# Rework of the side work around a two-layer DiT kernel: how the modulation vectors are built and paced, the engine for sum-of-squares, and the final normalisation tail

A Trainium2 kernel in Tile, reviewed for correctness before it was run.

## The reference

~~~python
import jax
import jax.numpy as jnp
from jax import lax
import numpy as np
D_MODEL = 1024
BATCH = 1
SEQ = 512
DEPTH = 2
CTX_LEN = 256
GRID_W = 64
HEAD_DIM = 64
NA_HEADS = 8
NA_WIDTH = NA_HEADS * HEAD_DIM
NA_KH = 8
NA_KW = 16
LRU_WIDTH = D_MODEL // 2
LRU_BLOCKS = 8
LRU_BLOCK_DIM = LRU_WIDTH // LRU_BLOCKS
LRU_C = 8.0
CONV_W = 4
SWA_Q_HEADS = 8
SWA_KV_HEADS = 2
SWA_Q_WIDTH = SWA_Q_HEADS * HEAD_DIM
SWA_KV_WIDTH = SWA_KV_HEADS * HEAD_DIM
SWA_WINDOW = 128
SWA_BLOCK = 128
ROPE_BASE = 10000.0
D_FF = 4 * D_MODEL
NORM_EPS = 1e-6
MASK_VALUE = -1e30
IN_SIZES = (NA_WIDTH, NA_WIDTH, NA_WIDTH, LRU_WIDTH, LRU_WIDTH, SWA_Q_WIDTH, SWA_KV_WIDTH, SWA_KV_WIDTH, D_MODEL, D_MODEL, D_MODEL)
IN_SPLITS = tuple(sum(IN_SIZES[:i + 1]) for i in range(len(IN_SIZES) - 1))
IN_WIDTH = sum(IN_SIZES)
BRANCH_SIZES = (NA_WIDTH, LRU_WIDTH, SWA_Q_WIDTH)
BRANCH_SPLITS = (NA_WIDTH, NA_WIDTH + LRU_WIDTH)
MIX_WIDTH = sum(BRANCH_SIZES)
kernel_name = 'hybrid_natten_rglru_swa_prefix_dit'
def rms_norm(x, g):
    xf = x.astype(jnp.float32)
    y = xf * lax.rsqrt(jnp.mean(xf * xf, axis=-1, keepdims=True) + NORM_EPS)
    return (y * g.astype(jnp.float32)).astype(x.dtype)
def modulate(h, shift, scale):
    return h * (1 + scale) + shift
def heads(t, n):
    return t.reshape(*t.shape[:-1], n, HEAD_DIM)
def axial_rope(n_tokens):
    t = jnp.arange(n_tokens, dtype=jnp.int32)
    row = (t // GRID_W).astype(jnp.float32)
    col = (t % GRID_W).astype(jnp.float32)
    n_freq = HEAD_DIM // 4
    inv_freq = ROPE_BASE ** (-jnp.arange(n_freq, dtype=jnp.float32) / n_freq)
    ang = jnp.concatenate([row[:, None] * inv_freq, col[:, None] * inv_freq], axis=-1)
    return jnp.cos(ang), jnp.sin(ang)
def apply_rope(t, cos, sin):
    tf = t.astype(jnp.float32)
    half = HEAD_DIM // 2
    t1, t2 = tf[..., :half], tf[..., half:]
    cs, sn = cos[None, :, None, :], sin[None, :, None, :]
    return jnp.concatenate([t1 * cs - t2 * sn, t2 * cs + t1 * sn], axis=-1).astype(t.dtype)
def context_attention(q, k, v, sink):
    B, T, H, d = q.shape
    G = k.shape[2]
    R = H // G
    qg = q.reshape(B, T, G, R, d)
    s = jnp.einsum('btgrd,bsgd->bgrts', qg, k, preferred_element_type=jnp.float32) * (d ** -0.5)
    if sink is not None:
        sk = jnp.broadcast_to(sink.astype(jnp.float32).reshape(1, G, R, 1, 1), (B, G, R, T, 1))
        s = jnp.concatenate([s, sk], axis=-1)
    p = jax.nn.softmax(s, axis=-1)
    if sink is not None:
        p = p[..., :-1]
    o = jnp.einsum('bgrts,bsgd->btgrd', p.astype(v.dtype), v)
    return o.reshape(B, T, H, d)
def neighbourhood_attention(q, k, v, kc, vc, rpb):
    B, S, H, d = q.shape
    rows = S // GRID_W
    kh = min(NA_KH, rows)
    kw = NA_KW
    scale = d ** -0.5
    qg = q.reshape(B, rows, GRID_W, H, d)
    kg = k.reshape(B, rows, GRID_W, H, d)
    vg = v.reshape(B, rows, GRID_W, H, d)
    col = np.arange(GRID_W)
    col_start = np.clip(col - kw // 2, 0, GRID_W - kw)
    col_idx = col_start[:, None] + np.arange(kw)[None, :]
    dc = col_idx - col[:, None] + (NA_KW - 1)
    rpb_c = rpb[:, :, dc]
    def one_row(r):
        rs = jnp.clip(r - kh // 2, 0, rows - kh)
        kn = lax.dynamic_slice_in_dim(kg, rs, kh, axis=1)[:, :, col_idx]
        vn = lax.dynamic_slice_in_dim(vg, rs, kh, axis=1)[:, :, col_idx]
        qr = lax.dynamic_index_in_dim(qg, r, axis=1, keepdims=False)
        s_loc = jnp.einsum('bwhd,biwjhd->bhwij', qr, kn, preferred_element_type=jnp.float32) * scale
        dr = rs + jnp.arange(kh) - r + (NA_KH - 1)
        bias = jnp.take(rpb_c, dr, axis=1).transpose(0, 2, 1, 3)
        s_loc = s_loc + bias.astype(jnp.float32)[None]
        s_ctx = jnp.einsum('bwhd,bchd->bhwc', qr, kc, preferred_element_type=jnp.float32) * scale
        logits = jnp.concatenate([s_loc.reshape(B, H, GRID_W, kh * kw), s_ctx], axis=-1)
        p = jax.nn.softmax(logits, axis=-1)
        p_loc = p[..., :kh * kw].reshape(B, H, GRID_W, kh, kw).astype(v.dtype)
        p_ctx = p[..., kh * kw:].astype(v.dtype)
        return (jnp.einsum('bhwij,biwjhd->bwhd', p_loc, vn)
                + jnp.einsum('bhwc,bchd->bwhd', p_ctx, vc))
    out = lax.map(one_row, jnp.arange(rows))
    return out.transpose(1, 0, 2, 3, 4).reshape(B, S, H, d)
def sliding_window_attention(q, k, v, kc, vc, sink):
    B, S, H, d = q.shape
    G = k.shape[2]
    R = H // G
    blk = SWA_BLOCK
    nb = S // blk
    qb = q.reshape(B, nb, blk, G, R, d)
    def band(t):
        tp = jnp.pad(t, ((0, 0), (blk, blk), (0, 0), (0, 0))).reshape(B, nb + 2, blk, G, d)
        return jnp.concatenate([tp[:, :-2], tp[:, 1:-1], tp[:, 2:]], axis=2)
    kb, vb = band(k), band(v)
    qpos = np.arange(blk)[:, None]
    kpos = np.arange(3 * blk)[None, :] - blk
    kabs = np.arange(nb)[:, None] * blk + kpos
    valid = ((np.abs(kpos - qpos) <= SWA_WINDOW)[None]
             & ((kabs >= 0) & (kabs < S))[:, None, :])
    scale = d ** -0.5
    s_loc = jnp.einsum('bnqgrd,bnkgd->bngrqk', qb, kb, preferred_element_type=jnp.float32) * scale
    s_loc = jnp.where(valid[None, :, None, None], s_loc, MASK_VALUE)
    s_ctx = jnp.einsum('bnqgrd,bcgd->bngrqc', qb, kc, preferred_element_type=jnp.float32) * scale
    sk = jnp.broadcast_to(sink.astype(jnp.float32).reshape(1, 1, G, R, 1, 1), (B, nb, G, R, blk, 1))
    p = jax.nn.softmax(jnp.concatenate([s_loc, s_ctx, sk], axis=-1), axis=-1)
    n_loc = 3 * blk
    p_loc = p[..., :n_loc].astype(v.dtype)
    p_ctx = p[..., n_loc:-1].astype(v.dtype)
    o = (jnp.einsum('bngrqk,bnkgd->bnqgrd', p_loc, vb)
         + jnp.einsum('bngrqc,bcgd->bnqgrd', p_ctx, vc))
    return o.reshape(B, S, H, d)
def centred_dwconv(x, w, b):
    T = x.shape[1]
    left = CONV_W // 2
    right = CONV_W - 1 - left
    xp = jnp.pad(x, ((0, 0), (left, right), (0, 0)))
    y = xp[:, 0:T] * w[0]
    for i in range(1, CONV_W):
        y = y + xp[:, i:i + T] * w[i]
    return y + b
def block_diag_linear(x, w, b):
    xb = x.reshape(*x.shape[:-1], LRU_BLOCKS, LRU_BLOCK_DIM)
    y = jnp.einsum('...nc,ncd->...nd', xb, w)
    return y.reshape(x.shape) + b
def rglru_coeffs(u, w_a, b_a, w_x, b_x, lam):
    r = jax.nn.sigmoid(block_diag_linear(u, w_a, b_a).astype(jnp.float32))
    i = jax.nn.sigmoid(block_diag_linear(u, w_x, b_x).astype(jnp.float32))
    log_a = -LRU_C * r * jax.nn.softplus(-lam.astype(jnp.float32))
    a = jnp.exp(log_a)
    mult = jnp.sqrt(-jnp.expm1(2.0 * log_a))
    return a, mult * i * u.astype(jnp.float32)
def linear_scan(a, b, h0, reverse):
    if reverse:
        a, b = jnp.flip(a, axis=1), jnp.flip(b, axis=1)
    b = b.at[:, 0].add(a[:, 0] * h0)
    def combine(l, r):
        return l[0] * r[0], r[0] * l[1] + r[1]
    _, h = lax.associative_scan(combine, (a, b), axis=1)
    return jnp.flip(h, axis=1) if reverse else h
def rg_lru_bidirectional(u_lat, u_ctx, w_a, b_a, w_x, b_x, lam):
    B, _, C = u_lat.shape
    y_lat = jnp.zeros(u_lat.shape, jnp.float32)
    y_ctx = jnp.zeros(u_ctx.shape, jnp.float32)
    for d in range(2):
        rev = d == 1
        a_c, b_c = rglru_coeffs(u_ctx, w_a[d], b_a[d], w_x[d], b_x[d], lam[d])
        h_c = linear_scan(a_c, b_c, jnp.zeros((B, C), jnp.float32), rev)
        h_c_final = h_c[:, 0] if rev else h_c[:, -1]
        a_l, b_l = rglru_coeffs(u_lat, w_a[d], b_a[d], w_x[d], b_x[d], lam[d])
        h_l = linear_scan(a_l, b_l, h_c_final, rev)
        y_lat = y_lat + h_l
        y_ctx = y_ctx + h_c
    return y_lat, y_ctx
def merge_branches(ys, gates, w_branch, w_out):
    w_parts = jnp.split(w_branch, BRANCH_SPLITS, axis=0)
    m = jax.nn.sigmoid(gates[0]) * (ys[0] @ w_parts[0])
    for y, g, w in zip(ys[1:], gates[1:], w_parts[1:]):
        m = m + jax.nn.sigmoid(g) * (y @ w)
    return m @ w_out
def sq_relu_mlp(h, w1, w2):
    return jnp.square(jax.nn.relu(h @ w1)) @ w2
def setup_inputs(seed: int = 0) -> dict:
    key = jax.random.key(seed)
    ks = jax.random.split(key, 24)
    f32 = jnp.float32
    L = DEPTH
    def nrm(k, shape, s):
        return s * jax.random.normal(k, shape, f32)
    u = jax.random.uniform(ks[16], (L, 2, LRU_WIDTH), f32, 0.9, 0.999)
    a0 = u ** (1.0 / LRU_C)
    lru_lambda = jnp.log(a0) - jnp.log1p(-a0)
    return {
        'x': nrm(ks[0], (BATCH, SEQ, D_MODEL), 1.0),
        'c': nrm(ks[1], (BATCH, D_MODEL), 1.0),
        'ctx': nrm(ks[2], (BATCH, CTX_LEN, D_MODEL), 1.0),
        'c_ctx': nrm(ks[3], (D_MODEL,), 1.0),
        'w_mod': nrm(ks[4], (L, D_MODEL, 6 * D_MODEL), 0.5 * D_MODEL ** -0.5),
        'b_mod': nrm(ks[5], (L, 6 * D_MODEL), 0.02),
        'norm1_g': 1.0 + nrm(ks[6], (L, D_MODEL), 0.05),
        'norm2_g': 1.0 + nrm(ks[7], (L, D_MODEL), 0.05),
        'w_in': nrm(ks[8], (L, D_MODEL, IN_WIDTH), D_MODEL ** -0.5),
        'na_rpb': nrm(ks[9], (L, NA_HEADS, 2 * NA_KH - 1, 2 * NA_KW - 1), 0.1),
        'conv_w': nrm(ks[10], (L, CONV_W, LRU_WIDTH), CONV_W ** -0.5),
        'conv_b': nrm(ks[11], (L, LRU_WIDTH), 0.01),
        'lru_wa': nrm(ks[12], (L, 2, LRU_BLOCKS, LRU_BLOCK_DIM, LRU_BLOCK_DIM), LRU_BLOCK_DIM ** -0.5),
        'lru_ba': nrm(ks[13], (L, 2, LRU_WIDTH), 0.01),
        'lru_wx': nrm(ks[14], (L, 2, LRU_BLOCKS, LRU_BLOCK_DIM, LRU_BLOCK_DIM), LRU_BLOCK_DIM ** -0.5),
        'lru_bx': nrm(ks[15], (L, 2, LRU_WIDTH), 0.01),
        'lru_lambda': lru_lambda,
        'swa_sink': nrm(ks[17], (L, SWA_Q_HEADS), 0.5),
        'w_branch': nrm(ks[18], (L, MIX_WIDTH, D_MODEL), NA_WIDTH ** -0.5),
        'w_out': nrm(ks[19], (L, D_MODEL, D_MODEL), D_MODEL ** -0.5),
        'w_ff1': nrm(ks[20], (L, D_MODEL, D_FF), D_MODEL ** -0.5),
        'w_ff2': nrm(ks[21], (L, D_FF, D_MODEL), D_FF ** -0.5),
        'final_g': 1.0 + nrm(ks[22], (D_MODEL,), 0.05),
    }
def reference(x, c, ctx, c_ctx, w_mod, b_mod, norm1_g, norm2_g, w_in, na_rpb, conv_w, conv_b,
              lru_wa, lru_ba, lru_wx, lru_bx, lru_lambda, swa_sink, w_branch, w_out, w_ff1, w_ff2, final_g):
    dt = x.dtype
    B, S, _ = x.shape
    rope_cos, rope_sin = axial_rope(S)
    cond_lat = jax.nn.silu(c)[:, None, :]
    cond_ctx = jax.nn.silu(c_ctx)[None, None, :]
    xc = ctx
    for l in range(DEPTH):
        update_ctx = l < DEPTH - 1
        mod_l = jnp.split(cond_lat @ w_mod[l] + b_mod[l], 6, axis=-1)
        mod_c = jnp.split(cond_ctx @ w_mod[l] + b_mod[l], 6, axis=-1)
        h = modulate(rms_norm(x, norm1_g[l]), mod_l[0], mod_l[1])
        hc = modulate(rms_norm(xc, norm1_g[l]), mod_c[0], mod_c[1])
        qa, ka, va, xb, gb, qs, ks, vs, ga, gr, gs = jnp.split(h @ w_in[l], IN_SPLITS, axis=-1)
        qac, kac, vac, xbc, gbc, qsc, ksc, vsc, gac, grc, gsc = jnp.split(hc @ w_in[l], IN_SPLITS, axis=-1)
        kac_h, vac_h = heads(kac, NA_HEADS), heads(vac, NA_HEADS)
        y_a = neighbourhood_attention(heads(qa, NA_HEADS), heads(ka, NA_HEADS), heads(va, NA_HEADS),
                                      kac_h, vac_h, na_rpb[l]).reshape(B, S, NA_WIDTH)
        u_lat = centred_dwconv(xb, conv_w[l], conv_b[l])
        u_ctx = centred_dwconv(xbc, conv_w[l], conv_b[l])
        r_lat, r_ctx = rg_lru_bidirectional(u_lat, u_ctx, lru_wa[l], lru_ba[l], lru_wx[l], lru_bx[l], lru_lambda[l])
        y_b = r_lat.astype(dt) * jax.nn.gelu(gb)
        ksc_h, vsc_h = heads(ksc, SWA_KV_HEADS), heads(vsc, SWA_KV_HEADS)
        qs_r = apply_rope(heads(qs, SWA_Q_HEADS), rope_cos, rope_sin)
        ks_r = apply_rope(heads(ks, SWA_KV_HEADS), rope_cos, rope_sin)
        y_c = sliding_window_attention(qs_r, ks_r, heads(vs, SWA_KV_HEADS), ksc_h, vsc_h,
                                       swa_sink[l]).reshape(B, S, SWA_Q_WIDTH)
        x = x + mod_l[2] * merge_branches((y_a, y_b, y_c), (ga, gr, gs), w_branch[l], w_out[l])
        if update_ctx:
            y_ac = context_attention(heads(qac, NA_HEADS), kac_h, vac_h, None).reshape(B, -1, NA_WIDTH)
            y_bc = r_ctx.astype(dt) * jax.nn.gelu(gbc)
            y_cc = context_attention(heads(qsc, SWA_Q_HEADS), ksc_h, vsc_h, swa_sink[l]).reshape(B, -1, SWA_Q_WIDTH)
            xc = xc + mod_c[2] * merge_branches((y_ac, y_bc, y_cc), (gac, grc, gsc), w_branch[l], w_out[l])
        h2 = modulate(rms_norm(x, norm2_g[l]), mod_l[3], mod_l[4])
        x = x + mod_l[5] * sq_relu_mlp(h2, w_ff1[l], w_ff2[l])
        if update_ctx:
            h2c = modulate(rms_norm(xc, norm2_g[l]), mod_c[3], mod_c[4])
            xc = xc + mod_c[5] * sq_relu_mlp(h2c, w_ff1[l], w_ff2[l])
    return rms_norm(x, final_g)
_drawn_inputs = setup_inputs
def setup_inputs(seed=0):
    import zlib
    import numpy as np
    out = dict(_drawn_inputs(seed))
    spreads = {}
    factors = {'na_rpb': 35.434, 'conv_b': 3.243, 'lru_ba': 64.0, 'lru_bx': 38.828, 'swa_sink': 64.0}
    for name, (base, spread) in spreads.items():
        noise = np.random.default_rng([zlib.crc32(name.encode()), seed]).standard_normal(out[name].shape)
        drawn = base * np.exp(spread * noise) if base else spread * noise
        out[name] = jnp.asarray(drawn.astype(out[name].dtype))
    for name, factor in factors.items():
        out[name] = (out[name] * factor).astype(out[name].dtype)
    return out
~~~

## The kernel before

This version passed the check below.

Parts that the change does not touch are left out, as marked.

~~~python
from collections import deque
from contextlib import ExitStack
import concourse.bass as bass
import concourse.tile as tile
from concourse import mybir
F32 = mybir.dt.float32
F32R = mybir.dt.float32r
AF = mybir.ActivationFunctionType
ALU = mybir.AluOpType
AX = mybir.AxisListType
ET = mybir.EngineType
D = 1024
S = 512
C = 256
T = S + C
L = 2
P = 128
PAD = 8
W = PAD + T
LAT = slice(PAD, PAD + S)
CTX = slice(PAD + S, W)
ALL = slice(PAD, W)
NFF = 8
WA = 4
LB = 3.436
PM1 = 1.954
MA = 2
PS = 0.75
RK = 1
POOLSS = 8
NF = 1
NG = 1
BA = ((1, 1, 1, 1), (2, 2, 0, 0))
GB = ((0, 0, 1, 3), (0, 0, 2, 6))
PS1 = 0.84
PA1 = 1.104
PSS = 7
WIDE = 7
WS = (1, 3, 5, 6)
GO = ('l00', 'g00', 'g10', 'x00', 'g01', 'g11')
RD = 2
NB = 50
WH = 12
PA = 1.789
PL = 1.398
PM = 1.106
HPS = {'gate10': 60, 'ws': -50, 'relu': 60, 'gate01': 60, 'xp': 60, 'gx': 20, 'sink1': 400}
GO = [(x[0], int(x[1]), int(x[2])) for x in GO]
EPS = 1e-6
GC0 = 0.7978845608028654
GC1 = 0.7978845608028654 * 0.044715
O_BM, O_N1, O_N2, O_CW, O_CB, O_BA, O_BX, O_LAM, O_SINK, O_FG, N_SM = 0, 48, 56, 64, 80, 84, 92, 100, 108, 116, 124
K_ID, K_SEL, K_PERM, K_MASK, K_COS, K_SIN, N_K = 0, 128, 132, 260, 644, 1156, 1668
def f(ap):
    return ap.bitcast(F32)
class GenSide:
    def __init__(self, period):
        self.period = period
        self.credit = 0.0
        self.q = deque()
# ... lines 61 to 68 left out
    def add(self, gen):
        self.q.append(gen)
class AttnSide:
    def __init__(self, period):
        self.period = period
        self.credit = 0.0
        self.q = deque()
# ... lines 76 to 81 left out
    def pv(self, u):
        if u.evac is not None:
            self.held.append(u)
            if u.evac[3] is not None:
                self.due, self.held = self.held, []
    def busy(self):
        return bool(self.q) or self.prev is not None or self.pp is not None or bool(self.due) or self.phase == 1
    def step(self):
        if self.phase == 0:
            for v in self.due:
                v.pv()
            self.due = []
            if self.prev is not None:
                self.prev.norm()
            self.cur = self.q.popleft() if self.q else None
# ... lines 97 to 108 left out
def build(tc, A, out):
    nc = tc.nc
    with ExitStack() as es:
        const = es.enter_context(tc.tile_pool(name="const", bufs=1))
        big = es.enter_context(tc.tile_pool(name="big", bufs=NB))
        whp = es.enter_context(tc.tile_pool(name="whp", bufs=WH))
        stp = es.enter_context(tc.tile_pool(name="stp", bufs=16))
        psg = es.enter_context(tc.tile_pool(name="psg", bufs=3, space=bass.MemoryType.PSUM))
        pss = es.enter_context(tc.tile_pool(name="pss", bufs=4, space=bass.MemoryType.PSUM))
        pso = es.enter_context(tc.tile_pool(name="pso", bufs=1, space=bass.MemoryType.PSUM))
        drp = es.enter_context(tc.tile_pool(name="drp", bufs=1, space=bass.MemoryType.DRAM))
        cnt = [0]
        def t3(name, dt=F32):
            cnt[0] += 1
            return big.tile([P, W], dt, tag="t3", name=f"{name}_{cnt[0]}")
        def pair(name):
            return (t3(name + "h", F32R), t3(name + "l", F32R))
        def st(name, n=8):
            cnt[0] += 1
            return stp.tile([P, 16], F32, tag="st", name=f"{name}_{cnt[0]}")
        wide = [0]
        def ps_l():
# ... lines 131 to 135 left out
            return psg.tile([P, 512], F32, tag="gl", name=f"gl_{cnt[0]}")
        def ps_c():
# ... lines 138 to 140 left out
            return psg.tile([P, 512], F32, tag="gl", name=f"gc_{cnt[0]}")
        def ps_s():
            cnt[0] += 1
            return pss.tile([P, 512], F32, tag="S", name=f"S_{cnt[0]}")
        def ps_o():
            cnt[0] += 1
            return pso.tile([P, 512], F32, tag="O", name=f"O_{cnt[0]}")
        act = nc.scalar.activation
        def hp(tag):
            return tc.high_priority(HPS[tag]) if HPS.get(tag) else ExitStack()
        V = nc.vector
# ... lines 152 to 173 left out
        def flush_deferred():
            while deferred:
                deferred.pop(0)[1]()
        def finish(side):
            while side.busy():
                side.step()
# ... lines 180 to 205 left out
        def w_tile(name, n, dt):
            return whp.tile([P, 1024], dt, tag="wh", name=f"{name}{n}")
# ... lines 208 to 235 left out
        PASSES = ((0, 0), (1, 0), (0, 1))
# ... lines 237 to 244 left out
        class Seg:
            def __init__(self, s, cols, ps):
                self.s, self.cols, self.ps = s, cols, ps
                self.n = cols.stop - cols.start
# ... lines 249 to 252 left out
        SL = Seg(0, LAT, ps_l)
        SC = Seg(1, CTX, ps_c)
        SA = Seg(0, slice(PAD, PAD + 256), ps_l)
        SB = Seg(0, slice(PAD + 256, PAD + 512), ps_c)
        def gemm1(w, c0, acts, seg, view=None):
# ... lines 258 to 264 left out
            return o
        def gemm(w, c0, acts, ctx=True, view=None):
            w_ahead()
            gl = gemm1(w, c0, acts, SL, view)
            gc = gemm1(w, c0, acts, SC) if ctx else None
            return gl, gc
        def gemm_first(ws_, acts, segs, done, seg1, order, before=None):
            n = len(acts) or 8
            seg = segs[0]
            os_ = {}
            with tc.manual_schedule(engines={ET.PE, ET.SP}) if before else ExitStack():
                for chunks, ks in order:
                    for k in ks:
                        if before and 0 in chunks:
                            before(k)
                        if before and 4 in chunks and k in (0, RK):
                            before(8 + (k > 0))
                        for i in chunks:
                            if k == 0:
                                os_[i] = ps_s()[:, 0:seg.n] if i == 3 else seg.new()
                            w = ws_(i)
                            for p_, (wi_, xi) in enumerate(PASSES):
                                mm(os_[i], w[wi_][:, k * P:(k + 1) * P], seg.nat(acts[k][xi]), start=(k == 0 and p_ == 0), stop=(k == n - 1 and p_ == 2))
                        if not before:
                            pump(seg.n * 3 * len(chunks) / 2400)
# ... lines 290 to 297 left out
        kc = const.tile([P, K_COS], F32, name="kc")
        ident = kc[:, K_ID:K_ID + P]
        perm = kc[:, K_PERM:K_PERM + P]
        mask = kc[:, K_MASK:K_MASK + 384]
        ones = const.tile([P, 1], F32, name="ones")
        nhalf = const.tile([P, 8], F32, name="nhalf")
        cc = const.tile([P, 16], F32, name="cc")
        sil = const.tile([P, 16], F32, name="sil")
        s32 = const.tile([P, 8, 32], F32, name="s32")
        sm = [const.tile([P, N_SM], F32, name=f"sm{l}") for l in range(L)]
        modT = [const.tile([P, 2, 48], F32, name=f"modT{l}") for l in range(L)]
        G1 = [const.tile([P, 2, 8], F32, name=f"G1_{l}") for l in range(L)]
        G2 = [const.tile([P, 2, 8], F32, name=f"G2_{l}") for l in range(L)]
        gt1 = [const.tile([P, 2, 8], F32, name=f"gt1_{l}") for l in range(L)]
        hb = [const.tile([P, 16], F32, name=f"hb{l}") for l in range(L)]
        sp2 = [const.tile([P, 16], F32, name=f"sp2_{l}") for l in range(L)]
        nsink = [const.tile([P, 8], F32, name=f"nsink{l}") for l in range(L)]
        silB = []
        mpart = const.tile([P, 2, 2, 48], F32, name="mpart")
        mk = [const.tile([P, 2, 2], F32, name=f"mk{k}") for k in range(8)]
        xsp = drp.tile([8, P, T], F32, name="xsp")
        nc.scalar.dma_start(cc, A["cc"])
        nc.sync.dma_start(kc[:, 0:K_PERM], A["kc"][:, 0:K_PERM])
        for l in range(L):
            nc.scalar.dma_start(sm[l], A["sm"][l])
        V.memset(ones, 1.0)
        V.memset(nhalf, -0.5)
        th = st("th")
        act(th, cc, AF.Tanh, scale=0.5)
        V.scalar_tensor_tensor(sil, th, 1.0, cc, op0=ALU.add, op1=ALU.mult)
        V.tensor_scalar(sil, sil, 0.5, None, op0=ALU.mult)
        V.memset(s32, 0.0)
        V.tensor_copy(s32[:, :, 0:2], sil.rearrange("p (k s) -> p k s", s=2))
        sel = kc[:, K_SEL:K_SEL + 2]
        def sil_rows():
            for n in range(4):
                silB.append(t3("sil"))
                ps = ps_s()
                for k in range(4):
                    c = 2 * (4 * (n % 2) + k) + n // 2
                    mm(ps[:, k * P:(k + 1) * P], sil[:, c:c + 1].to_broadcast([P, P]), ident, start=True, stop=True)
                act(silB[n][:, 0:512], ps, AF.Copy)
            silB.append(t3("junk"))
        def finish_but(side, n):
            while len(side.q) > n:
                side.step()
        def mod_chunks(l, lo, hi, ahead):
            seq = [(c, i) for c in range(lo, hi) for i in range(2)]
            raws = deque()
            def ld(n):
                if n < len(seq):
                    c, i = seq[n]
                    r = t3("mr")
                    nc.sync.dma_start(r[:, 0:512], A["w_mod"][l, c][:, i * 512:(i + 1) * 512])
                    raws.append(r)
            for n in range(ahead):
                ld(n)
            yield
            for n, (c, i) in enumerate(seq):
                r = raws.popleft()
                for s in range(2):
                    V.scalar_tensor_tensor(
                        r[:, 0:512] if s else silB[4][:, 0:512], r[:, 0:512], 1.0, silB[2 * s + i][:, 0:512], op0=ALU.mult, op1=ALU.mult, accum_out=mpart[:, i, s, c:c + 1]
                    )
                    yield
                r = None
                ld(n + ahead)
                if n % 16 == 15:
                    g = c // 8
                    cs = slice(8 * g, 8 * g + 8)
                    for s in range(2):
                        V.tensor_tensor(modT[l][:, s, cs], mpart[:, 0, s, cs], mpart[:, 1, s, cs], op=ALU.add)
                        V.tensor_tensor(modT[l][:, s, cs], modT[l][:, s, cs], sm[l][:, O_BM + 8 * g:O_BM + 8 * g + 8], op=ALU.add)
                        if g == 1:
                            V.scalar_tensor_tensor(G1[l][:, s], modT[l][:, s, cs], 1.0, sm[l][:, O_N1:O_N1 + 8], op0=ALU.add, op1=ALU.mult)
                        if g == 2:
                            V.tensor_scalar(gt1[l][:, s], modT[l][:, s, cs], 0.5, None, op0=ALU.mult)
                        if g == 4:
                            V.scalar_tensor_tensor(G2[l][:, s], modT[l][:, s, cs], 1.0, sm[l][:, O_N2:O_N2 + 8], op0=ALU.add, op1=ALU.mult)
        def smalls():
            lam, na, e, s2, acc, s_, mx = (st(x) for x in ("lam", "na", "e", "s2", "acc", "sx", "mx"))
            for l in range(L):
                V.tensor_copy(lam[:, 8 * l:8 * l + 8], sm[l][:, O_LAM:O_LAM + 8])
            V.tensor_scalar(mx, lam, -1.0, 0.0, op0=ALU.mult, op1=ALU.max)
            V.tensor_scalar(na, lam, -1.0, None, op0=ALU.mult)
            V.tensor_tensor(na, na, lam, op=ALU.min)
            act(e, na, AF.Exp)
            V.tensor_scalar(acc, e, 2.0, None, op0=ALU.add)
            V.reciprocal(acc, acc)
            V.tensor_tensor(s_, e, acc, op=ALU.mult)
            V.tensor_tensor(s2, s_, s_, op=ALU.mult)
            V.tensor_scalar(acc, s2, 1.0 / 19.0, 1.0 / 17.0, op0=ALU.mult, op1=ALU.add)
            for n in (15, 13, 11, 9, 7, 5, 3, 1):
                V.tensor_tensor(acc, acc, s2, op=ALU.mult)
                V.tensor_scalar(acc, acc, 1.0 / n, None, op0=ALU.add)
            V.tensor_tensor(acc, acc, s_, op=ALU.mult)
            V.scalar_tensor_tensor(acc, acc, 2.0, mx, op0=ALU.mult, op1=ALU.add)
            for l in range(L):
                V.tensor_scalar(sp2[l][:, 0:8], acc[:, 8 * l:8 * l + 8], 2.0, None, op0=ALU.mult)
                V.tensor_scalar(sp2[l][:, 8:16], acc[:, 8 * l:8 * l + 8], -4.0, None, op0=ALU.mult)
        class Sumsq:
            def __init__(self, pool=POOLSS):
                self.pool = pool
                self.acc = {}
                self.n = {}
            def add(self, x, seg):
                s = t3("sq")
                c = seg.cols
                a = self.acc.get(seg)
                with hp("ss"):
                    act(s[:, c], x[:, c], AF.Square)
                    if a is None:
                        self.acc[seg] = s
                    else:
                        self.n[seg] = self.n.get(seg, 1) + 1
                        (nc.gpsimd if self.n[seg] < self.pool else V).tensor_tensor(a[:, c], a[:, c], s[:, c], op=ALU.add)
        def rstd_sum(acc, seg, ps):
            nt = seg.n // P
            for i in range(nt):
                mm(ps[:, i:i + 1], acc[:, seg.cols][:, i * P:(i + 1) * P], ones, start=True, stop=True)
            v, r, y = st("v"), st("r"), st("y")
            V.tensor_scalar(v[:, 0:nt], ps[:, 0:nt], 1.0 / D, EPS, op0=ALU.mult, op1=ALU.add)
            nc.gpsimd.tensor_tensor(r[:, 0:nt], v[:, 0:nt], nhalf[:, 0:nt], op=ALU.pow)
            V.tensor_tensor(y[:, 0:nt], r[:, 0:nt], r[:, 0:nt], op=ALU.mult)
            V.scalar_tensor_tensor(y[:, 0:nt], y[:, 0:nt], -0.5, v[:, 0:nt], op0=ALU.mult, op1=ALU.mult)
            V.scalar_tensor_tensor(r[:, 0:nt], y[:, 0:nt], 1.5, r[:, 0:nt], op0=ALU.add, op1=ALU.mult)
            return r
        def rstd_row(r, seg, rb):
            for i in range(seg.n // P):
                mm(rb[:, i * P:(i + 1) * P], r[:, i:i + 1].to_broadcast([P, P]), ident, start=True, stop=True)
            return rb[:, 0:seg.n]
        def rstd(acc, seg):
            return rstd_row(rstd_sum(acc, seg, ps_s()), seg, ps_s())
        def normed(hs, k, x, rb, G, sh, seg, pad):
            c = seg.cols
            if len(hs) == k:
                hs.append(pair("h"))
            h, lo = hs[k]
            tmp = t3("nt")
            with hp("nm"):
                V.scalar_tensor_tensor(tmp[:, c], x[:, c], G, rb, op0=ALU.mult, op1=ALU.mult)
                act(h[:, c], tmp[:, c], AF.Identity, bias=sh)
                V.scalar_tensor_tensor(lo[:, c], tmp[:, c], sh, f(h[:, c]), op0=ALU.add, op1=ALU.subtract)
                if pad:
                    act(h[:, 0:PAD], f(h[:, S:S + PAD]), AF.Copy)
                    V.tensor_copy(lo[:, 0:PAD], f(lo[:, S:S + PAD]))
        def split(dst, x, c):
            act(dst[0][:, c], x[:, c], AF.Copy)
            V.tensor_tensor(dst[1][:, c], x[:, c], f(dst[0][:, c]), op=ALU.subtract)
        HALF = (slice(0, 64), slice(64, 128))
        class Unit:
            def __init__(self, heads, nkeys, evac=None, sink=None):
                self.heads = heads
                self.nk = nkeys
                self.evac = evac
                self.sink = sink
            def qk(self):
                self.S, self.T = [], []
                for h in self.heads:
                    qs, qc = h["q"]
                    self.S.append(ps_s())
                    self.T.append(ps_s()[:, 0:256] if self.nk > 512 else None)
                    o = 0
                    for kc_, n in h["keys"]:
                        if kc_ is None:
                            ends = lambda t: t[:, LAT].rearrange("p (a c) -> p a c", a=4)[:, 0::3]
                            rk, rl = ends(h["kk"]), ends(h["kl"])
# ... lines 465 to 511 left out
            def transpose(self):
# ... lines 513 to 517 left out
                for i, h in enumerate(self.heads):
                    pt = self.p[i]
                    act(pt[:, 0:n0], self.S[i][:, 0:n0], AF.Copy)
                    if self.T[i] is not None:
                        act(pt[:, 512:640], self.T[i], AF.Copy)
                    h["pt"] = pt
            def pv(self):
                if self.evac is None:
                    return
                hh, get_o, oc, done = self.evac
                o = get_o()
                nt = self.nk // P
                for j in range(nt):
                    for h in hh:
                        half = HALF[h["half"]]
                        vt, vc = h["v"][j]
                        mm(
                            o[half, oc:oc + P],
                            vt[:, vc:vc + 64],
# ... lines 537 to 539 left out
                            tile_position=(0, 64 * h["half"]),
                            skip_group_check=True,
                        )
                if done is not None:
                    done(o)
        class OTile:
            def __init__(self):
                self.t = None
            def __call__(self):
                if self.t is None:
                    self.t = ps_o()
                return self.t
# ... lines 552 to 554 left out
        for _ in range(36):
            mm(o, z[:, 0:P], z[:, 0:512], start=True, stop=True)
        z = o = None
        def load_x(l, k, t):
            nc.sync.dma_start(t[:, ALL], A["xc"][k] if l == 0 else xsp[k])
        x = []
        for k in range(8):
            t = t3("x")
            nc.sync.dma_start(t[:, LAT], A["xc"][k][:, 0:S])
            x.append(t)
        x0 = x
        hs0 = hs = []
        ss0 = ss = Sumsq(0)
        for k in range(8):
            ss.add(x[k], SL)
        rbl = t3("rb")
        b0v = sm[0][:, O_BM:O_BM + 16].rearrange("p (c k) -> p c k", c=2)
        wms = {}
        rows = {}
        def wm_load(k):
            if k < 8:
                wms[k] = [t3("wm") for _ in range(4)]
                for i in range(4):
                    nc.sync.dma_start(wms[k][i][:, 0:512], A["w_mod0"][k][:, i * 512:(i + 1) * 512])
        def mod0(k):
            wm = wms.pop(k)
            ps = ps_s()
            for kk in range(8):
                c = kk % 4
                mm(ps[32 * c:32 * c + 32, 0:256], s32[:, kk], wm[kk // 2][:, kk % 2 * 256:(kk % 2 + 1) * 256], start=(kk < 4), stop=(kk >= 4), tile_position=(0, 32 * c), skip_group_check=True)
            row = t3("row")
            act(row[:, 0:256], ps[:, 0:256], AF.Copy)
            rows[k] = row
        def mod1(k):
            row = rows.pop(k)
            pk = ps_s()[:, 0:4]
            for c in range(2):
                mm(pk[:, 2 * c:2 * c + 2], row[:, c * P:(c + 1) * P], sel, start=True, stop=True)
            V.tensor_tensor(mk[k], pk.rearrange("p (c s) -> p c s", c=2), b0v[:, :, k:k + 1].to_broadcast([P, 2, 2]), op=ALU.add)
            V.scalar_tensor_tensor(mk[k][:, 1], mk[k][:, 1], 1.0, sm[0][:, O_N1 + k:O_N1 + k + 1].to_broadcast([P, 2]), op0=ALU.add, op1=ALU.mult)
            if k:
                normed0(k)
        def normed0(k, rb=None):
            normed(hs0, k, x0[k], rbl[:, LAT] if rb is None else rb, mk[k][:, 1, 0:1], mk[k][:, 0, 0:1], SL, True)
        def start(k):
            if k == 0:
# ... lines 601 to 604 left out
                wm_load(2)
                with tc.manual_schedule(engines={ET.Activation, ET.DVE}):
                    mod0(0)
                    mod1(0)
                    r = rstd_sum(ss0.acc[SL], SL, ps_l())
                    w_split(0)
                    mod0(1)
                    rb = rstd_row(r, SL, ps_s())
                    act(rbl[:, LAT], rb, AF.Copy)
                    normed0(0, rb)
                    w_split(1)
                    mod1(1)
# ... lines 617 to 644 left out
        for l in range(L):
            full = l == 0
            CA = ALL if full else LAT
            nseg = 2 if full else 1
            FS = (SL, SC)[:nseg]
            HS = (SL, SC) if full else (SA, SB)
# ... lines 651 to 670 left out
            KK = [t3("KK", F32R) for _ in range(2)]
            KL = [t3("KL", F32R) for _ in range(2)]
# ... lines 673 to 739 left out
            QT = {}
            def q_part(t, seg, ps):
                if t not in QT:
                    QT[t] = [t3("Q", F32R) for _ in range(2)]
                Q = QT[t]
# ... lines 745 to 758 left out
                later(1.0, prep_q)
            def first_done(i, seg, ps):
                if i == 0:
                    if seg is SL:
# ... lines 763 to 835 left out
            def na_tile(t):
# ... lines 837 to 840 left out
                Q = [t3("Q", F32R) for _ in range(2)]
# ... lines 842 to 876 left out
            KK = KL = vs = None
# ... lines 878 to 992 left out
            def add_sink(gts):
                def sink_(j, pl, pc):
                    tt = gts.pop(0)
                    with hp("sink%d" % l):
                        V.scalar_tensor_tensor(tt[:, LAT], tt[:, LAT], 1.0, pl, op0=ALU.add, op1=ALU.mult)
                        if full:
# ... lines 999 to 1004 left out
            for jp in range(4):
# ... lines 1006 to 1009 left out
                for n, e, d in GO:
                    if n == "g":
                        if d == len(gts):
                            gts.append([t3("tau") for _ in range(2)])
                        lru_gate(jp, lw, uu, e, d, gts[d])
                    if n == "l":
# ... lines 1016 to 1024 left out
                if jp == 0:
                    flush_deferred()
                    finish(attn)
                    if WIDE & 1:
                        wide[0] = 1
                for ja in range(sum(BA[l][:jp]), sum(BA[l][:jp + 1])):
                    gg = [t3("ga") for _ in range(2)]
                    for jj in range(2):
                        gate(("wi", l, 26 + 2 * ja + jj), gg[jj])
                    branch(ya, 0, ja, add_sink(gg))
                    if ja == 3:
                        ya = None
                for j in range(sum(GB[l][:jp]), sum(GB[l][:jp + 1])):
                    gb.append(t3("gb"))
                    gate(("wi", l, 34 + j), gb[-1])
            finish(lru)
            if l == 0:
                sil_rows()
                misc.period = PM
                for lo, hi in ((16, 24), (24, 40), (40, 48)):
                    misc.add(mod_chunks(0, lo, hi, MA))
            mhl = []
            for jp in range(4):
                for j in range(2 * jp, 2 * jp + 2):
                    if j >= sum(GB[l]):
                        gb.append(t3("gb"))
                        gate(("wi", l, 34 + j), gb[-1])
                sk = add_sink(gb)
                def sink2(j, pl, pc):
                    sk(j, pl, pc)
                    d = pair("mm")
                    split(d, m[j], CA)
                    mhl.append(d)
                branch(yb, 1, jp, sink2)
            yb = h = m = None
            finish_but(misc, 2)
            wide[0] = 1 if WIDE & 2 else 0
            x = []
            ss = Sumsq()
            for j in range(8):
                t = t3("x")
                load_x(l, j, t)
                x.append(t)
            def x_add(j, seg, ps, gcol):
                c = seg.cols
                with hp("xa"):
                    V.scalar_tensor_tensor(x[j][:, c], ps, gcol, x[j][:, c], op0=ALU.mult, op1=ALU.add)
            for j in range(4):
                w = w_get("wo", l, j)
                w_ahead()
                for seg in HS:
                    x_add(j, seg, gemm1(w, 0, mhl, seg), gt1[l][:, seg.s, j:j + 1])
                    ss.add(x[j], seg)
            held = [w_get("wo", l, j) for j in range(4, 8)]
            w_ahead()
            h2 = []
            def n2(seg, k, rb):
                normed(h2, k, x[k], rb, G2[l][:, seg.s, k:k + 1], modT[l][:, seg.s, 24 + k:25 + k], seg, False)
            for n, seg in enumerate(HS):
                for j in range(4, 8):
                    x_add(j, seg, gemm1(held[j - 4], 0, mhl, seg), gt1[l][:, seg.s, j:j + 1])
                    ss.add(x[j], seg)
                    if n:
                        finish_but(misc, 1)
                        for k in (2 * j - 8, 2 * j - 7):
                            n2(HS[0], k, rb)
                if n == 0:
                    rb = rstd(ss.acc[seg], seg)
            def second(ss=ss):
                rb = rstd(ss.acc[HS[1]], HS[1])
                for k in range(8):
                    n2(HS[1], k, rb)
            later(LB if full else LB / 2, second)
            held = mhl = rb = None
            wide[0] = 1 if WIDE & 4 else 0
            af = {}
            ss = Sumsq()
            def relu2(r, ps_, seg):
                act(r[:, seg.cols], ps_, AF.Relu)
            def relu2_end(r, d, c):
                V.tensor_tensor(r[:, c], r[:, c], r[:, c], op=ALU.mult)
                split(d, r, c)
            for fb in range(NFF + 1):
                if fb < NFF:
                    lst = [pair("a") for _ in range(4)]
                    af[fb] = lst
                    if fb == 0:
                        rs_ = [t3("r") for _ in range(4)]
                        def mlp_done(i, seg, ps):
                            with hp("relu"):
                                relu2(rs_[i], ps, seg)
                            if seg is HS[0] and i < 3:
                                return
                            for n in range(4) if seg is HS[0] else (i,):
                                relu2_end(rs_[n], lst[n], seg.cols)
                        got = [w_get("w1", l, i) for i in range(4)]
                        w_ahead()
                        gemm_first(got.__getitem__, h2, HS, mlp_done, range(4), [(range(4), range(8))])
                        got = None
                        rs_ = None
                        if l + 1 < L:
                            finish(misc)
                            misc.period = PM1
                            misc.add(mod_chunks(l + 1, 0, 48, 6))
                    else:
                        for i in range(4):
                            w = w_get("w1", l, 4 * fb + i)
                            w_ahead()
                            r = t3("r")
                            for seg in FS:
                                relu2(r, gemm1(w, 0, h2, seg), seg)
                            relu2_end(r, lst[i], CA)
                if fb > 0:
                    if fb == NFF:
                        wide[0] = 1 if WIDE & 8 else 0
                    a = af.pop(fb - 1)
                    if fb == NFF:
                        h2 = None
                        finish(misc)
                        silB.clear()
                    held = {}
                    order = [(jp, seg, (jj,)) for jp in range(4) for jj in range(2) for seg in FS]
                    if fb == NFF:
                        order = [(jp, seg, (0, 1)) for seg in HS for jp in range(4)]
                        hs = []
                        def n1(seg, k, rb, x=x, hs=hs, l=l):
                            if l + 1 < L:
                                normed(hs, k, x[k], rb, G1[l + 1][:, seg.s, k:k + 1], modT[l + 1][:, seg.s, k:k + 1], seg, seg.s == 0)
                                return
                            if k % 2 == 0:
                                fin.append(t3("out"))
                            o = fin[-1]
                            i = k % 2
                            V.scalar_tensor_tensor(o[:, i * 256:(i + 1) * 256], x[k][:, seg.cols], sm[0][:, O_FG + k:O_FG + k + 1], rb, op0=ALU.mult, op1=ALU.mult)
                            if i:
                                q0 = seg.cols.start - PAD
                                nc.sync.dma_start(out[k - 1:k + 1, :, q0:q0 + 256].rearrange("k p n -> p k n"), o[:, 0:512].rearrange("p (k n) -> p k n", k=2))
                        fin = []
                        def second(ss=ss, n1=n1, seg=HS[1]):
                            rb = rstd(ss.acc[seg], seg)
                            for k in range(8):
                                n1(seg, k, rb)
                    for jp, seg, jjs in order:
                        if jp not in held:
                            held[jp] = w_get("w2", l, fb - 1, jp)
                            w_ahead()
                        for jj in jjs:
                            j = 2 * jp + jj
                            x_add(j, seg, gemm1(held[jp], jj * 512, a, seg), modT[l][:, seg.s, 40 + j:41 + j])
                            if fb == NFF:
                                ss.add(x[j], seg)
                                if seg is HS[1]:
                                    n1(HS[0], j, rb)
                        if fb == NFF and jp == 3 and seg is HS[0]:
                            rb = rstd(ss.acc[seg], seg)
                    if fb == NFF and full:
                        for j in range(8):
                            nc.sync.dma_start(xsp[j], x[j][:, ALL])
                    a = held = None
            if full:
                later(LB, second)
            else:
                second()
def layouts(np, i):
    f4 = np.float32
    def cols(w, n):
        l, k, c = w.shape
        return np.ascontiguousarray(w.reshape(l, k // P, P, c // P, P).transpose(0, 3, 2, 1, 4)).reshape(l, c // P, P, n)
    def blocks(w, nb):
        l, k, c = w.shape
        v = w.reshape(l, nb, k // nb // P, P, c // P // 2, 2, P)
        return np.ascontiguousarray(v.transpose(0, 1, 4, 3, 5, 2, 6)).reshape(l, nb, c // P // 2, P, 1024)
    def per_p(a):
        return a.reshape(*a.shape[:-1], a.shape[-1] // P, P)
    d = {}
    xt = np.concatenate([i["x"][0], i["ctx"][0]], axis=0)
    d["xc"] = np.ascontiguousarray(xt.T).reshape(8, P, T)
    cc = np.stack([i["c"][0], i["c_ctx"]], axis=0)
    d["cc"] = np.ascontiguousarray(cc.reshape(2, 8, P).transpose(2, 1, 0)).reshape(P, 16)
    d["w_mod"] = np.ascontiguousarray(i["w_mod"].transpose(0, 2, 1)).reshape(L, 48, P, D)
    d["w_mod0"] = np.ascontiguousarray(i["w_mod"][0, :, 0:2048].reshape(8, P, 2, 8, P).transpose(3, 1, 0, 2, 4)).reshape(8, P, 2048)
    d["w_in"] = cols(i["w_in"], 1024)
    d["w_branch"] = blocks(i["w_branch"], 3)
    d["w_out"] = cols(i["w_out"], 1024)
    d["w_ff1"] = cols(i["w_ff1"], 1024)
    d["w_ff2"] = blocks(i["w_ff2"], NFF)
    lw = np.zeros((L, 4, 2, 64, 2, 2, 2, 64), f4)
    for ax, nm in enumerate(("lru_wa", "lru_wx")):
        lw[:, :, :, :, :, :, ax] = i[nm].reshape(L, 2, 4, 2, 64, 64).transpose(0, 2, 4, 3, 1, 5)[:, :, None]
    d["lru_w"] = lw.reshape(L, 4, P, 512)
    sm = np.zeros((L, P, N_SM), f4)
    sm[:, :, O_BM:O_BM + 48] = per_p(i["b_mod"]).transpose(0, 2, 1)
    sm[:, :, O_N1:O_N1 + 8] = per_p(i["norm1_g"]).transpose(0, 2, 1)
    sm[:, :, O_N2:O_N2 + 8] = per_p(i["norm2_g"]).transpose(0, 2, 1)
    sm[:, :, O_CW:O_CW + 16] = per_p(i["conv_w"]).transpose(0, 3, 2, 1).reshape(L, P, 16)
    sm[:, :, O_CB:O_CB + 4] = per_p(i["conv_b"]).transpose(0, 2, 1)
    for o, nm in ((O_BA, "lru_ba"), (O_BX, "lru_bx"), (O_LAM, "lru_lambda")):
        sm[:, :, o:o + 8] = per_p(i[nm]).transpose(0, 3, 1, 2).reshape(L, P, 8)
    sm[:, :, O_SINK:O_SINK + 8] = i["swa_sink"][:, None, :]
    sm[:, :, O_FG:O_FG + 8] = per_p(i["final_g"]).T[None]
    d["sm"] = sm
    q = np.arange(P)
    r, w = q // 16, q % 16
    key = np.arange(256)
    g, kr, kc = key // P, (key % P) // 16, key % 16
    neg = f4(-1e30)
    rpb = np.concatenate([i["na_rpb"].reshape(L, 8, 15 * 31), np.full((L, 8, 1), neg, f4)], axis=2)
    idx = np.full((P, 2, 256), 15 * 31, np.int64)
    kcol = g * 16 + kc
# ... lines 1234 to 1243 left out
    idx[:, 0][ok] = (dr * 31 + dc)[ok]
    d["bias"] = np.ascontiguousarray(rpb[:, :, idx.reshape(-1)].reshape(L, 8, P, 512))
    kc_ = np.zeros((P, N_K), f4)
    kc_[:, K_ID:K_ID + P] = np.eye(P, dtype=f4)
# ... lines 1248 to 1261 left out
_INS = ["xc", "cc", "w_mod0", "w_mod", "w_in", "w_branch", "w_out", "w_ff1", "w_ff2", "lru_w", "sm", "bias", "kc"]
def kernel(**inputs):
# ... lines 1264 to 1271 left out
    for name in _INS:
        a = _np.ascontiguousarray(laid[name])
        arrays[f"in_{name}_dram"] = a
        args[name] = nc.dram_tensor(f"in_{name}_dram", a.shape, _mybir.dt.from_np(a.dtype), kind="ExternalInput").ap()
    out = nc.dram_tensor("out_0_dram", (8, P, S), _mybir.dt.float32, kind="ExternalOutput").ap()
# ... lines 1277 to 1282 left out
~~~

## The change

The change takes load off PE, PSUM and GpSimd. The replicated conditioning rows for the VectorE modulation products are now loaded from a widened `cc` input and turned into SiLU by a generator on the `misc` side queue. The factor 0.5 is folded into the products, layer 1 skips context modulation chunks that nothing uses, and the last layer-0 modulation group may run on into the first MLP block. Sum-of-squares adds move to VectorE, and the last two output chunks of the final norm go through ScalarE and GpSimd so that they overlap VectorE's six.

~~~diff
--- before.py
+++ after.py
@@ -22,13 +22,12 @@
 ALL = slice(PAD, W)
 NFF = 8
 WA = 4
 LB = 3.436
-PM1 = 1.954
+PM1 = 2.35
 MA = 2
 PS = 0.75
 RK = 1
-POOLSS = 8
 NF = 1
 NG = 1
 BA = ((1, 1, 1, 1), (2, 2, 0, 0))
 GB = ((0, 0, 1, 3), (0, 0, 2, 6))
@@ -42,9 +41,10 @@
 NB = 50
 WH = 12
 PA = 1.789
 PL = 1.398
-PM = 1.106
+PM = 1.08
+PMW = 1.7
 HPS = {'gate10': 60, 'ws': -50, 'relu': 60, 'gate01': 60, 'xp': 60, 'gx': 20, 'sink1': 400}
 GO = [(x[0], int(x[1]), int(x[2])) for x in GO]
 EPS = 1e-6
 GC0 = 0.7978845608028654
@@ -315,9 +315,9 @@
         silB = []
         mpart = const.tile([P, 2, 2, 48], F32, name="mpart")
         mk = [const.tile([P, 2, 2], F32, name=f"mk{k}") for k in range(8)]
         xsp = drp.tile([8, P, T], F32, name="xsp")
-        nc.scalar.dma_start(cc, A["cc"])
+        nc.scalar.dma_start(cc, A["cc"][:, 0:16])
         nc.sync.dma_start(kc[:, 0:K_PERM], A["kc"][:, 0:K_PERM])
         for l in range(L):
             nc.scalar.dma_start(sm[l], A["sm"][l])
         V.memset(ones, 1.0)
@@ -329,21 +329,23 @@
         V.memset(s32, 0.0)
         V.tensor_copy(s32[:, :, 0:2], sil.rearrange("p (k s) -> p k s", s=2))
         sel = kc[:, K_SEL:K_SEL + 2]
         def sil_rows():
+            for n in range(5):
+                silB.append(t3("sil"))
+                if n < 4:
+                    nc.sync.dma_start(silB[n][:, 0:512], A["cc"][:, 16 + 512 * n:16 + 512 * (n + 1)])
+            yield
             for n in range(4):
-                silB.append(t3("sil"))
-                ps = ps_s()
-                for k in range(4):
-                    c = 2 * (4 * (n % 2) + k) + n // 2
-                    mm(ps[:, k * P:(k + 1) * P], sil[:, c:c + 1].to_broadcast([P, P]), ident, start=True, stop=True)
-                act(silB[n][:, 0:512], ps, AF.Copy)
-            silB.append(t3("junk"))
+                act(silB[4][:, 0:512], silB[n][:, 0:512], AF.Tanh, scale=0.5)
+                V.scalar_tensor_tensor(silB[n][:, 0:512], silB[4][:, 0:512], 1.0, silB[n][:, 0:512], op0=ALU.add, op1=ALU.mult)
+                yield
         def finish_but(side, n):
             while len(side.q) > n:
                 side.step()
         def mod_chunks(l, lo, hi, ahead):
             seq = [(c, i) for c in range(lo, hi) for i in range(2)]
+            ns = lambda c: 2 if l + 1 < L or c < 16 else 1
             raws = deque()
             def ld(n):
                 if n < len(seq):
                     c, i = seq[n]
@@ -354,19 +356,19 @@
                 ld(n)
             yield
             for n, (c, i) in enumerate(seq):
                 r = raws.popleft()
-                for s in range(2):
+                for s in range(ns(c)):
                     V.scalar_tensor_tensor(
-                        r[:, 0:512] if s else silB[4][:, 0:512], r[:, 0:512], 1.0, silB[2 * s + i][:, 0:512], op0=ALU.mult, op1=ALU.mult, accum_out=mpart[:, i, s, c:c + 1]
+                        r[:, 0:512] if s else silB[4][:, 0:512], r[:, 0:512], 0.5, silB[2 * s + i][:, 0:512], op0=ALU.mult, op1=ALU.mult, accum_out=mpart[:, i, s, c:c + 1]
                     )
                     yield
                 r = None
                 ld(n + ahead)
                 if n % 16 == 15:
                     g = c // 8
                     cs = slice(8 * g, 8 * g + 8)
-                    for s in range(2):
+                    for s in range(ns(c)):
                         V.tensor_tensor(modT[l][:, s, cs], mpart[:, 0, s, cs], mpart[:, 1, s, cs], op=ALU.add)
                         V.tensor_tensor(modT[l][:, s, cs], modT[l][:, s, cs], sm[l][:, O_BM + 8 * g:O_BM + 8 * g + 8], op=ALU.add)
                         if g == 1:
                             V.scalar_tensor_tensor(G1[l][:, s], modT[l][:, s, cs], 1.0, sm[l][:, O_N1:O_N1 + 8], op0=ALU.add, op1=ALU.mult)
@@ -395,23 +397,19 @@
             for l in range(L):
                 V.tensor_scalar(sp2[l][:, 0:8], acc[:, 8 * l:8 * l + 8], 2.0, None, op0=ALU.mult)
                 V.tensor_scalar(sp2[l][:, 8:16], acc[:, 8 * l:8 * l + 8], -4.0, None, op0=ALU.mult)
         class Sumsq:
-            def __init__(self, pool=POOLSS):
-                self.pool = pool
+            def __init__(self):
                 self.acc = {}
-                self.n = {}
             def add(self, x, seg):
                 s = t3("sq")
                 c = seg.cols
                 a = self.acc.get(seg)
-                with hp("ss"):
-                    act(s[:, c], x[:, c], AF.Square)
-                    if a is None:
-                        self.acc[seg] = s
-                    else:
-                        self.n[seg] = self.n.get(seg, 1) + 1
-                        (nc.gpsimd if self.n[seg] < self.pool else V).tensor_tensor(a[:, c], a[:, c], s[:, c], op=ALU.add)
+                act(s[:, c], x[:, c], AF.Square)
+                if a is None:
+                    self.acc[seg] = s
+                else:
+                    V.tensor_tensor(a[:, c], a[:, c], s[:, c], op=ALU.add)
         def rstd_sum(acc, seg, ps):
             nt = seg.n // P
             for i in range(nt):
                 mm(ps[:, i:i + 1], acc[:, seg.cols][:, i * P:(i + 1) * P], ones, start=True, stop=True)
@@ -563,9 +561,9 @@
             nc.sync.dma_start(t[:, LAT], A["xc"][k][:, 0:S])
             x.append(t)
         x0 = x
         hs0 = hs = []
-        ss0 = ss = Sumsq(0)
+        ss0 = ss = Sumsq()
         for k in range(8):
             ss.add(x[k], SL)
         rbl = t3("rb")
         b0v = sm[0][:, O_BM:O_BM + 16].rearrange("p (c k) -> p c k", c=2)
@@ -1038,10 +1036,10 @@
                     gb.append(t3("gb"))
                     gate(("wi", l, 34 + j), gb[-1])
             finish(lru)
             if l == 0:
-                sil_rows()
                 misc.period = PM
+                misc.add(sil_rows())
                 for lo, hi in ((16, 24), (24, 40), (40, 48)):
                     misc.add(mod_chunks(0, lo, hi, MA))
             mhl = []
             for jp in range(4):
@@ -1057,8 +1055,9 @@
                     mhl.append(d)
                 branch(yb, 1, jp, sink2)
             yb = h = m = None
             finish_but(misc, 2)
+            misc.period = PMW
             wide[0] = 1 if WIDE & 2 else 0
             x = []
             ss = Sumsq()
             for j in range(8):
@@ -1122,9 +1121,8 @@
                         gemm_first(got.__getitem__, h2, HS, mlp_done, range(4), [(range(4), range(8))])
                         got = None
                         rs_ = None
                         if l + 1 < L:
-                            finish(misc)
                             misc.period = PM1
                             misc.add(mod_chunks(l + 1, 0, 48, 6))
                     else:
                         for i in range(4):
@@ -1134,8 +1132,10 @@
                             for seg in FS:
                                 relu2(r, gemm1(w, 0, h2, seg), seg)
                             relu2_end(r, lst[i], CA)
                 if fb > 0:
+                    if fb == 1 and l + 1 < L:
+                        finish_but(misc, 1)
                     if fb == NFF:
                         wide[0] = 1 if WIDE & 8 else 0
                     a = af.pop(fb - 1)
                     if fb == NFF:
@@ -1159,11 +1159,20 @@
                             if i:
                                 q0 = seg.cols.start - PAD
                                 nc.sync.dma_start(out[k - 1:k + 1, :, q0:q0 + 256].rearrange("k p n -> p k n"), o[:, 0:512].rearrange("p (k n) -> p k n", k=2))
                         fin = []
-                        def second(ss=ss, n1=n1, seg=HS[1]):
+                        def second(ss=ss, n1=n1, seg=HS[1], x=x, l=l):
                             rb = rstd(ss.acc[seg], seg)
-                            for k in range(8):
+                            if l + 1 == L:
+                                xg = t3("xg")
+                                for i in range(2):
+                                    act(xg[:, i * 256:(i + 1) * 256], x[6 + i][:, seg.cols], AF.Copy, scale=sm[0][:, O_FG + 6 + i:O_FG + 7 + i])
+                                rbs = t3("rb")
+                                act(rbs[:, 0:256], rb, AF.Copy)
+                                for i in range(2):
+                                    nc.gpsimd.tensor_tensor(xg[:, i * 256:(i + 1) * 256], xg[:, i * 256:(i + 1) * 256], rbs[:, 0:256], op=ALU.mult)
+                                nc.scalar.dma_start(out[6:8, :, 256:512].rearrange("k p n -> p k n"), xg[:, 0:512].rearrange("p (k n) -> p k n", k=2))
+                            for k in range(8 if l + 1 < L else 6):
                                 n1(seg, k, rb)
                     for jp, seg, jjs in order:
                         if jp not in held:
                             held[jp] = w_get("w2", l, fb - 1, jp)
@@ -1199,9 +1208,9 @@
     d = {}
     xt = np.concatenate([i["x"][0], i["ctx"][0]], axis=0)
     d["xc"] = np.ascontiguousarray(xt.T).reshape(8, P, T)
     cc = np.stack([i["c"][0], i["c_ctx"]], axis=0)
-    d["cc"] = np.ascontiguousarray(cc.reshape(2, 8, P).transpose(2, 1, 0)).reshape(P, 16)
+    d["cc"] = np.concatenate([cc.reshape(2, 8, P).transpose(2, 1, 0).reshape(P, 16), np.broadcast_to(cc.reshape(1, 2 * D), (P, 2 * D))], axis=1)
     d["w_mod"] = np.ascontiguousarray(i["w_mod"].transpose(0, 2, 1)).reshape(L, 48, P, D)
     d["w_mod0"] = np.ascontiguousarray(i["w_mod"][0, :, 0:2048].reshape(8, P, 2, 8, P).transpose(3, 1, 0, 2, 4)).reshape(8, P, 2048)
     d["w_in"] = cols(i["w_in"], 1024)
     d["w_branch"] = blocks(i["w_branch"], 3)
~~~

## The check

The check is the build for the chip, then a run in the instruction-level simulator with its race detector on. The run must end, and the outputs must be finite and agree with the reference within bounds. The ways it can end:

A. it passes
B. a data race: two accesses to the same memory (SBUF, PSUM or DRAM) that nothing orders, a PSUM bank conflict among them
C. a semaphore race: a wait that different increments can meet, or an increment or clear that is not ordered with a wait and can change what the wait sees
D. deadlock or hang: instructions wait on each other for ever, whether the build finds the cycle, the simulator stops, or the run times out
E. NaN or inf turns up in an output or on the way
F. wrong values: finite, but they differ from the reference by more than the check allows
G. a read of memory that was never written or still holds another tile's data, or an access out of bounds
H. the build refuses the kernel: no space, an operand or instruction that the hardware rules do not allow, or a check of the builder such as low-precision accumulation
I. the chip stops the program with an error

## The review, before the run

**Replicated rows.** The host appends `cc.reshape(1, 2 * D)` after 16 columns. Columns `16 + 512 * n` for n = 0..3 therefore hold c[0:512], c[512:1024], c_ctx[0:512] and c_ctx[512:1024]. The old PE build used `c = 2 * (4 * (n % 2) + k) + n // 2`, that is s = n // 2 and half n % 2. This matches the reader's `silB[2 * s + i]`. The small `cc` tile now loads `A["cc"][:, 0:16]`, so its shape still fits. The concatenation stays fp32.

**The 0.5 factor.** The rows become (tanh(c/2) + 1)·c, and the product scalar changes from 1.0 to 0.5. `sil` keeps its own 0.5 and now feeds only `s32`. The scaling is applied once on each path.

**Order on the `misc` queue.** The queue is `sil_rows`, (16,24), (24,40), (40,48). `finish_but` counts generators from the front, so `finish_but(misc, 2)` drains the rows and (16,24) before `gt1` is read. The later `finish_but(misc, 1)` drains (24,40) before `n2` reads `G2` and columns 24..31. `mod_chunks` touches `silB` only after its first yield, when the row generator has been exhausted. `silB[4]` serves as Tanh scratch and then as the junk output. Those are ordinary tracked hazards.

**The moved `finish(misc)`.** (40,48) may now be unfinished when `mod_chunks(l + 1, 0, 48, 6)` is queued. Its result, columns 40..47, is first read by `x_add` in the fb = 1 section. `if fb == 1 and l + 1 < L: finish_but(misc, 1)` stands ahead of that read, after the w1 GEMMs. It leaves only the layer-1 generator. At fb = NFF `finish(misc)` still precedes `silB.clear()` and `n1`'s reads of `G1[1]`.

**Skipped context chunks.** For l = 1, `ns(c)` is 2 for c < 16 and 1 afterwards. Groups 0 and 1 therefore still produce both halves, which the layer-1 input norm needs. After that, the layer-1 segments that index the modulation vectors are SL, SA and SB, all with s = 0. The visible readers of `gt1[1]`, `G2[1]` and `modT[1]` index with `seg.s`, so the unwritten s = 1 parts are never read. The `mpart` sums use the same `ns`.

**Slots of `big` (50).** Rows take five tiles, as before. At the fb = 1 boundary the count is x 8, h2 16, two `a` sets 16 and silB 5, which is 45. Two `mr` tiles make 47. When the layer-1 stream starts with six loads the program-order count can reach 51. The old order reached 52 at the end of the w1 section. It is not a cycle: the first `mr` tile's VectorE products need only that tile and `silB`, and the w2 matmuls that free the old `a` set need no new `big` tile. `second` now names `x` as a default, but `n1` already held the same list.

**Final tail.** SB starts at token 256. `xg` covers chunks 6 and 7 and writes `out[6:8, :, 256:512]`; `n1` runs k = 0..5, three complete pairs. Coverage is exact and disjoint. The slice `O_FG + 6 + i:O_FG + 7 + i` ends at 124, which equals `N_SM`. `rb` lies in PSUM, which GpSimd cannot reach, and the code copies it to `rbs` first. ScalarE and VectorE both read that bank; Tile serialises same-bank access, and the start-up code already reads `rb` from both engines.

**Sum-of-squares.** The square and the add keep their tiles and order; only the engine changes. No `ss` key exists in `HPS`, so dropping `hp("ss")` does nothing. All visible `Sumsq` calls were updated.

**Least trusted.** The first doubt is `act(..., AF.Copy, scale=sm[0][...])`, a Copy with a per-partition scale. The Trainium skill's "ScalarE: Activation LUTs" allows a [128,1] scale operand on an ACTIVATE, and this one adds no tensor bias. The second is a slot deadlock from the new pacing, which the count above argues against.

Chances: A 0.87, B 0.01, C 0.01, D 0.04, E 0.01, F 0.02, G 0.01, H 0.02, I 0.01

Forecast: A

## The result

The version passed the check. It also gave the right result on a Trainium2 chip.

## Which parts matter

Each of these was run through the same check:

- the change without its part at lines 346 to 368 (from `raws = deque()`) of the kernel before: gave wrong values ("output 0 (1, 512, 1024): relative error 8.372e-01 (under 2e-2 is asked for); farthest at (0, 113, 420): -6.829883575439453 for 0.5395699143409729")
- the change without its part at lines 1138 to 1203 (from `if fb == NFF:`) of the kernel before: was refused by the build ("IndexError: slice (Some(16), Some(528), None) for dimension 1 is out of range [0, 16] for [128, 16] /   line 264, in gemm1: pump(seg.n * 3 / 2400) /   line 169, in pump: s.step()")

## Why

**The 0.5 moved with the rows.** The new rows hold (tanh(c/2) + 1)·c, which is twice SiLU. The missing half is supplied in `r[:, 0:512], 0.5, silB[2 * s + i][:, 0:512]`. The older path keeps its own half, `V.tensor_scalar(sil, sil, 0.5, None, op0=ALU.mult)`, and in the printed lines feeds only `s32`. The run without the part at lines 346 to 368 decides this. With the scalar back at 1.0, modulation columns 16..47 of layer 0 and all 48 of layer 1 lose the half, and the check reported a relative error of 8.372e-01. That part also holds `ns`, but reverting `ns` only computes columns that no visible line reads.

**The host layout and the device slice agree.** `cc` grows from 16 to 16 + 2048 columns, and the four slices `16 + 512 * n:16 + 512 * (n + 1)` end at 2064. Slice n holds source n // 2 and half n % 2, which is what `silB[2 * s + i]` asks for. Without the part at lines 1138 to 1203 the input stays [128, 16], and the build refuses the slice 16 to 528. The trace passes through `gemm1`, `pump` and `s.step()`, so the row generator is advanced from inside the GEMMs. That run stopped there. It says nothing of the moved `finish_but` or the new tail, which belong to the same part.

**Queue order stands in for data order.** Tile orders only accesses that were traced, so each reader must be traced after its writer.
- `misc.add(sil_rows())` comes before the three `mod_chunks`.
- `finish_but(misc, 2)` leaves at most (24,40) and (40,48), so `gt1` is complete before `x_add` uses it.
- The `finish_but(misc, 1)` inside the norm loop completes (24,40) before `n2`.
- `if fb == 1 and l + 1 < L: finish_but(misc, 1)` completes (40,48) before the first `modT[l][:, seg.s, 40 + j:41 + j]`. Placed below that `x_add` loop, it could let columns 40..47 be read before they were written (not run).

**Skipped context chunks.** For layer 1, `ns(c)` is 2 below chunk 16. `G1[1]` and shift columns 0..7 thus exist for both sources, and `n1` of layer 0 reads both. From chunk 16 on, only s = 0 is written, and the layer-1 segments that index these modulation vectors, SL, SA and SB, all have s = 0. Putting the threshold at 8 would leave the context half of `G1[1]` unwritten while `normed` still reads it (not run).

**The final tail.** `rb` lies in PSUM, and the tail copies it with `act(rbs[:, 0:256], rb, AF.Copy)` before GpSimd multiplies by it. The Trainium skill's "PSUM — Partial Sum Buffer" page says GpSimd cannot touch PSUM and that the compiler back end rejects such an operand, so passing `rb` directly would have broken it (not run). Chunks 6 and 7 go to `out[6:8, :, 256:512]`, and `range(8 if l + 1 < L else 6)` leaves three whole pairs to `n1`. An odd limit would have left the last chunk that `n1` computes without its store, since the DMA is under `if i:` (not run).

**Slots.** By program order the `t3` tag can reach at least 51 live tiles against 50 slots from fb = 1 on. The build went through, so no slot cycle exists in this order.

**Not settled.** The new pacing constants, the `Sumsq` engine change, the `ns` rule and the tail were never left out alone. Lines 61 to 68, the rest of `GenSide`, are not printed; that it serves its front generator first is inferred from `finish_but`.

## On a chip

ScalarE and VectorE both read the final `rb` in one PSUM bank. Tile orders such accesses, and the check counts a PSUM bank conflict as a data race, so the pass speaks against a collision there. The rows depended on the table-based Tanh before too, through `sil`; "ScalarE: Activation LUTs" describes it as an approximation. Here the chip run gave the right result; how close it came to the bound is not shown.

## The review in hindsight

The forecast was right. The deciding step was tracing the factor through both paths: "`sil` keeps its own 0.5 and now feeds only `s32`. The scaling is applied once on each path." The run with that part left out failed with wrong values, so this was the place where the numbers hung on one constant.

The layout step, that columns `16 + 512 * n` match `silB[2 * s + i]`, was also the right thing to work out. The run without the widened `cc` was refused on exactly the first of those slices.

The two places given least trust, the per-partition scale on `AF.Copy` and the slot count of 51 against 50, both held. The review closed the slot doubt by showing that the tiles which free slots need no new `big` tile, rather than by the count alone, and the build agrees.

The statement that the row generator is exhausted before `mod_chunks` touches `silB` rests on the queue serving its front first. That body is not printed, so it could only be inferred.

## What to carry to other kernels

When a scale factor moves from a stored operand into its consumers, list every producer and every reader of the operand and confirm that the factor is applied exactly once on each path; leaving out one side here gave finite but grossly wrong values. When a kernel starts slicing a widened input, check the host layout and every device slice against the new width together. When a drain of queued side work is moved later, find the first reader of each result and confirm the drain still stands before it in code order.
